# A change to a kernel

A Trainium2 kernel in raw Bass. Each change is traced through the code before it is run; then its result is given, and at the end why.

## The inputs

From the reference program:

~~~python
D_MODEL = 1024
BATCH = 1
SEQ = 256
DEPTH = 2
N_A_LAYERS = DEPTH // 2
N_B_LAYERS = DEPTH - N_A_LAYERS
D_SSM = D_MODEL
SSM_GROUP = 16
N_GROUPS = D_SSM // SSM_GROUP
STATE = 64
N_HEADS = 16
HEAD_DIM = 64
D_ATT = N_HEADS * HEAD_DIM
D_FF = 2816
CONV_W = 3
Q_BLOCK = 128
EPS = 1e-6
DT_MIN = 1e-3
DT_MAX = 1e-1
N_HEADS_A = 16
N_KV_A = 4
HEAD_DIM_A = 64
WINDOW = 128
N_HEADS_B = 8
KEY_DIM_B = 128
VAL_DIM_B = 128
CONV_K = 4
CHUNK = 64
NUM_BUCKETS = 32
MAX_DISTANCE = 128
DN_ALPHA = (2 * DEPTH) ** 0.25
DN_BETA = (8 * DEPTH) ** -0.25
LN_EPS = 1e-5
NORM_EPS = 1e-6
NEG_INF = -1e30
Q_A = N_HEADS_A * HEAD_DIM_A
KV_W = N_KV_A * HEAD_DIM_A
QK_B = N_HEADS_B * KEY_DIM_B
V_B = N_HEADS_B * VAL_DIM_B
CONV_CH = 2 * QK_B + V_B
SPLIT_SIZES = (Q_A, KV_W, KV_W, CONV_CH, N_HEADS_B, N_HEADS_B, V_B, 2 * D_MODEL)
N_IN = sum(SPLIT_SIZES)
SPLIT_POINTS = tuple(int(s) for s in np.cumsum(SPLIT_SIZES)[:-1])
_drawn_inputs = setup_inputs
def setup_inputs(seed=0):
    out = dict(first_inputs(seed))
    for name, value in second_inputs(seed + 1).items():
        if name != "x":
            out[name + "_2"] = value
    return out
def setup_inputs(seed=0):
    import zlib
    import numpy as np
    out = dict(_drawn_inputs(seed))
    spreads = {}
    factors = {'norm_mix': 5.139,
     'norm_ffn': 2.668,
     'norm_kv': 5.112,
     'norm_final': 2.723,
     'ssm_a_re': 8.0,
     'ssm_b_re': 3.231,
     'ssm_b_im': 3.204,
     'ssm_c_re': 3.255,
     'ssm_c_im': 3.207,
     'ffn_conv_b': 7.917,
     'dn_norm_g_2': 6.942,
     'sinks_2': 8.0,
     'rel_bias_2': 3.131}
    for name, (base, spread) in spreads.items():
        noise = np.random.default_rng([zlib.crc32(name.encode()), seed]).standard_normal(out[name].shape)
        drawn = base * np.exp(spread * noise) if base else spread * noise
        out[name] = __import__('jax').numpy.asarray(drawn.astype(out[name].dtype))
    for name, factor in factors.items():
        out[name] = (out[name] * factor).astype(out[name].dtype)
    return out
~~~

## The kernel

This version passes the check below. Parts that the changes do not touch are left out, as marked.

~~~python
import math
from contextlib import ExitStack
import numpy as np
import concourse.bass as bass
from concourse import mybir
F32 = mybir.dt.float32
F32R = mybir.dt.float32r
ALU = mybir.AluOpType
ACT = mybir.ActivationFunctionType
AX_X = mybir.AxisListType.X
P = 128
SEQ = 256
D = 1024
KT = D // P
# ... lines 15 to 17 left out
DEPTH = 2
# ... lines 19 to 23 left out
GROUPS, GH, ST = 64, 16, 64
PAIRS = GROUPS // 2
Q = 4
NC_ = SEQ // Q
A1, A4_, F0, A8_, A16, A32, POWERS = 0, 3, 4, 8, 9, 10, 11
RING = 4
HEADS, HD = 16, 64
# ... lines 31 to 33 left out
LEVELS = 7
N_IN = 7696
BUCKETS = 32
PK, PN = 4, 512
RAW, SPL = 2, 3
TRP = 4
# ... lines 40 to 46 left out
SIDE = CONV_COLS + 3
C_ID, C_LE, C_LT, C_GT, C_ONE = (i * P for i in range(5))
C_LVL = 5 * P
C_PAIR = C_LVL + LEVELS * P
C_NEGU = C_PAIR + 8
C_NEGL = C_NEGU + P
C_EPS = C_NEGL + P
C_SAME = C_EPS + 1
# ... lines 55 to 79 left out
def plan():
    panels, gemms = [], {}
    def add(name, w, index, ktiles, columns):
        cols = []
# ... lines 84 to 123 left out
def build(nc, T, out):
# ... lines 125 to 127 left out
    with es:
        def sb(name, shape, dt=F32, stack=es):
            return stack.enter_context(nc.sbuf_tensor(name, shape, dt))
        sems = {}
        def sem(name):
            if name not in sems:
                sems[name] = es.enter_context(nc.semaphore(name))
            return sems[name]
# ... lines 136 to 141 left out
        xn = sb("xn", [P, TT, D])
        cst = sb("cst", [P, N_CONST])
        cols = sb("cols", [P, 6, 104])
        bdw_hi = sb("bdw_hi", [P, DEPTH, KT, 16], F32R)
# ... lines 146 to 150 left out
        snk = sb("snk", [P, DEPTH, HEADS])
        dng = sb("dng", [P, DEPTH, DK])
        def const(at, n=P):
            return cst[:, at:at + n]
        ident = const(C_ID)
        gb = sb("gb", [P, 2, D])
        tb = sb("tb", [P, 2, SEQ])
        s1 = ExitStack()
        uT = sb("uT", [P, KT, SEQ], F32, s1)
        Bm = sb("Bm", [P, 4, 2, PAIRS, 32], F32, s1)
        bu = sb("bu", [P, 2, PAIRS, NC_], F32, s1)
# ... lines 162 to 172 stand in the diff
        BT = sb("BT", [P, RING, 4, 2, P], F32, s1a)
        s1a.close()
        s1b = ExitStack()
        CAm = sb("CAm", [P, RING, Q, 2, 4, 32], F32, s1b)
        s1b.close()
        s1.close()
# ... lines 179 to 194 stand in the diff
        hbuf = sb("hbuf", [P, 2, 2, SEQ], F32, s2)
        s2.close()
        s3 = ExitStack()
        kT = sb("kT", [P, KT, SEQ], F32, s3)
        qT = sb("qT", [P, KT, SEQ], F32, s3)
        vn_ = sb("vnat", [P, TT, D], F32, s3)
        SW = 3 * P
        zS = sb("zS", [P, HEADS, SW], F32, s3)
        spS = sb("spS", [P, HEADS, SW], F32, s3)
        s3.close()
# ... lines 205 to 233 left out
        acc = [es.enter_context(nc.psum_tensor(f"acc{i}", [P, 1024], F32)) for i in range(2)]
        trp = [es.enter_context(nc.psum_tensor(f"trp{i}", [P, 512], F32)) for i in range(TRP)]
        ftab_d = nc.dram_tensor("ftab_d", (HEADS, P, P), F32, kind="Internal").ap()
        raw_loaded = [sem(f"raw_loaded{i}") for i in range(RAW)]
        hi_ready, lo_ready, panel_used = sem("hi_ready"), sem("lo_ready"), sem("panel_used")
        acc_ready = sem("acc_ready")
        acc_freed = [sem("acc_freed0"), sem("acc_freed1")]
        use, filled = {}, {}
        n_use = n_fill = 0
        def uses(name, count, gemm=None):
            nonlocal n_use, n_fill
            use[name] = n_use
            for j in range(count):
                if gemm:
                    filled[n_use] = (panel_used, gemms[gemm][j][-1] + 1)
                else:
                    n_fill += 1
                    filled[n_use] = (acc_ready, n_fill)
                n_use += 1
        def gemm_uses(name):
            uses(name, len(gemms[name]), name)
# ... lines 255 to 265 stand in the diff
                n_use += 2
            if f + RING < 8:
                uses(f"BT{f + RING}", 1)
        use["y"] = n_use
        n_use += 2
        gemm_uses("glu")
        gemm_uses("up0"), gemm_uses("down0")
        gemm_uses("kv")
        for half in range(2):
            gemm_uses(f"q{half}"), uses(f"z{half}", 4)
# ... lines 276 to 305 left out
        def y_tiles(f, n=1):
            return A4(use["y"] + f // 4)[:, f % 4:f % 4 + n]
        def wait_filled(eng, u):
            eng.wait_ge(*filled[u])
        def freed(u):
            return acc_freed[u % 2], 1
# ... lines 312 to 327 left out
        def gain_of(name):
            c0, c1 = cols[:, 0, :], cols[:, 1, :]
            if name.startswith("ln"):
                j, i = int(name[2]), int(name[4])
                at = (i * 3 + j) * 8
                return c0[:, 48 + at:48 + at + 8], c1[:, at:at + 8]
            at = {"mix0": 0, "mix1": 8, "ffn0": 16, "ffn1": 24, "kv": 32, "final": 96}[name]
# ... lines 335 to 345 left out
        def bc(ap, axis, n):
            a = ap.unsqueeze(axis)
            shape = list(a.shape)
            shape[axis] = n
            return a.to_broadcast(shape)
        class Steps:
# ... lines 352 to 356 left out
            def settle(self, but=0):
                self.eng.wait_ge(self.sem, self.n - but)
        def wait_evacuated(eng, u):
            eng.wait_ge(acc_freed[u % 2], u // 2 + 1)
        def rows_of(name):
            src = T[name]
            letters = " ".join("abcd"[:len(src.shape)])
            return src.rearrange(f"{letters} -> ({letters})").rearrange("(r c) -> r c", c=P)
        def parts_of_bu(f, k):
            if f % 2 == 0:
                return trp[k][:, 0:2 * NC_]
            return acc[(use[f"bu{f}"] + k // 2) % 2][:, k % 2 * 512:k % 2 * 512 + 2 * NC_]
        block = es.enter_context(nc.Block())
        @block.sync
        def _(sp):
            sp.dma_start(pn[:, 0, :], T["ssm_a_re"][0].rearrange("(k a) p -> k (a p)", a=2)).then_inc(sem("ssm_a_in"), 16)
# ... lines 373 to 384 stand in the diff
                sp.dma_start(row[:, :, 0, :], T["a_log_2"].partition_broadcast(P)).then_inc(sem("misc_in"), 16)
                sp.dma_start(row[:, :, 1, :], T["dt_bias_2"].partition_broadcast(P)).then_inc(sem("misc_in"), 16)
                sp.dma_start(snk[:, :, :], T["sinks_2"].partition_broadcast(P)).then_inc(sem("misc_in"), 16)
                sp.dma_start(dng[:, :, :], T["dn_norm_g_2"].partition_broadcast(P)).then_inc(sem("misc_in"), 16)
            for p, (w, index, k0, kt, (c0, c1)) in enumerate(panels):
                if p >= n_panels:
                    break
                src = T[w]
# ... lines 393 to 401 stand in the diff
                if p == SPL + 4:
                    sp.wait_ge(sem("CAm_ready"), 16)
                if p == SPL + 6:
                    sp.wait_ge(sem("E_ready"), 4)
                    sp.dma_start(cst[:, P:C_PAIR], T["const_masks"][:, P:C_PAIR]).then_inc(sem("masks_in"), 16)
                slot, half = raw[:, p % RAW, 0:kt, :], PN // 2
                if c1 == c0 + half:
                    sp.dma_start(slot, src[:, :, c0:c0 + PN]).then_inc(raw_loaded[p % RAW], 32)
                else:
                    sp.dma_start(slot[:, :, 0:half], src[:, :, c0:c0 + half]).then_inc(raw_loaded[p % RAW], 16)
                    sp.dma_start(slot[:, :, half:PN], src[:, :, c1:c1 + half]).then_inc(raw_loaded[p % RAW], 16)
            for t in range(TT):
                sp.wait_ge(sem("out_ready"), t + 1)
                sp.dma_start(out[0, t * P:t * P + P, :], x[:, t, :]).then_inc(sem("out_stored"), 16)
            sp.wait_ge(sem("out_stored"), 16 * TT)
        @block.gpsimd
        def _(pool):
# ... lines 419 to 421 left out
            def do(ins):
                step(ins)
                step.settle()
            for i, ((name, n, first),) in enumerate(COLUMN_TILES[2:], 2):
                pool.dma_start(stage[0:n, i, :], rows_of(name)[first:first + n, :]).then_inc(sem("conv_cols_in"), 16)
            nc.gpsimd.memset(Bm[0:ST, :, :, :, GH:32].rearrange("p l r k h -> p (l r k) h"), 0.0).then_inc(sem("Bm_cleared"), 1)
# ... lines 428 to 433 left out
            def load_gain(name):
                if name == "final":
                    pool.dma_start(gb[:, 0, :], T["norm_final"].partition_broadcast(P)).then_inc(sem("gain_in"), 32)
                else:
                    j, i = int(name[2]), int(name[4])
                    pool.dma_start(gb[:, 0, :], T["ln_g_2"][i, j].partition_broadcast(P)).then_inc(sem("gain_in"), 16)
                    pool.dma_start(gb[:, 1, :], T["ln_b_2"][i, j].partition_broadcast(P)).then_inc(sem("gain_in"), 16)
            def less_bias(name):
                bias = gain_of(name)[1]
                for g in range(4):
# ... lines 444 to 447 left out
                    ks = slice(2 * g, 2 * g + 2)
                    tt(hbuf[:, n % 2], xT_hi[:, ks, :].bitcast(F32), bc(bias[:, ks], 2, SEQ), ALU.subtract).then_inc(sem("less_bias"), 1)
            def natural(name):
# ... lines 451 to 460 left out
                pool.sem_inc(sem("xnat_ready"), 1)
# ... lines 462 to 466 left out
            for i in range(DEPTH):
# ... lines 468 to 473 left out
                tt(biasL[:, :, :], biasL[:, :, :], bc(const(C_NEGU), 1, HEADS), ALU.add).then_inc(sem("bias_ready"), 1)
                pool.wait_ge(sem("alo_ready"), 2 * (i + 1))
                for t in range(TT):
                    nc.gpsimd.tensor_copy(Ti[:, t], bc(ident, 1, DH)).then_inc(sem("Ti_init"), 1)
                for t in range(TT):
                    pool.wait_ge(sem("decay_exp"), 2 * (TT * i + t + 1))
                    tt(AT[:, t], AT[:, t], bc(const(C_LE), 1, DH), ALU.mult).then_inc(sem("decay_ready"), 1)
                    do(tt(L[:, t], L[:, t], bc(const(C_GT), 1, DH), ALU.mult))
                    tt(L[:, t], L[:, t], bc(sm[:, 0, t, :], 2, P), ALU.mult).then_inc(sem("decay_ready"), 1)
# ... lines 483 to 505 left out
        def _(act):
# ... lines 507 to 509 left out
            for i, parts in enumerate(COLUMN_TILES[:2]):
                at = 0
                for name, n in parts:
                    act.dma_start(stage[at:at + n, i, :], rows_of(name)[:n, :]).then_inc(sem("cols_in"), 16)
                    at += n
            act.dma_start(relb[:, :], T["rel_bias_2"]).then_inc(sem("buckets_in"), 16)
            act.dma_start(bsel[:, :], T["const_buckets"]).then_inc(sem("buckets_in"), 16)
            def split_hi(p):
                if p >= n_panels:
                    return
                act.wait_ge(raw_loaded[p % RAW], 32 * (p // RAW + 1))
                if p >= SPL:
                    act.wait_ge(panel_used, p - SPL + 1)
                kt = panels[p][3]
                A(w_hi[:, p % SPL, 0:kt, :], raw[:, p % RAW, 0:kt, :], ACT.Copy).then_inc(hi_ready, 1)
            def gemm(name, evacuate, after=None, columns=None):
                for j, ps in enumerate(gemms[name][:columns]):
                    for p in ps[:-1]:
                        split_hi(p + SPL)
                    evacuate(j, use[name] + j)
                    split_hi(ps[-1] + SPL)
                    if after:
                        after(j, use[name] + j)
# ... lines 533 to 535 left out
            def tsplit(name, gain=None, bias=None):
                for g in range(4):
# ... lines 538 to 540 left out
                    if gain is None:
                        A(xT_hi[:, 2 * g:2 * g + 2, :], tr, ACT.Copy).then_inc(sem("xhi_ready"), 2)
# ... lines 543 to 550 left out
            def ffn(f):
# ... lines 552 to 567 left out
                def hidden(j, u):
                    wait_evacuated(act, u)
                    A(hT_hi[:, 2 * j:2 * j + 2, :], hbuf[:, (f * 11 + j) % 2], ACT.Copy).then_inc(sem("hhi_ready"), 1)
# ... lines 571 to 575 left out
            A(par[:, 2, :], acc[u % 2][:, 2 * PAIRS:3 * PAIRS], ACT.Exp).then_inc(*freed(u))
            step.settle()
            act.sem_inc(sem("par_ready"), 1)
# ... lines 579 to 582 left out
            for i, parts in enumerate(COLUMN_TILES):
                n = sum(q[1] for q in parts)
                ins = A(cols[:, i, 0:n], acc[u % 2][:, i * P:i * P + n], ACT.Copy)
                if i < 5:
                    step(ins)
            step.settle()
            ins.then_inc(*freed(u))
            wait_evacuated(act, u)
            act.wait_ge(sem("angle_ready"), 1)
            A(par[:, 11, :], par[:, 4, :], ACT.Sin).then_inc(sem("trig_ready"), 1)
            A(par[:, 6, :], par[:, 4, :], ACT.Sin, scale=0.5).then_inc(sem("trig_ready"), 1)
            split_hi(0)
# ... lines 595 to 608 stand in the diff
                v = acc[u % 2][:, :].rearrange("p (f k a h) -> p f k a h", f=8, k=4, a=2)
                for a in range(2):
                    rows = slice(a * ST, a * ST + ST)
                    step(A(CT[rows, r].rearrange("p (f k) h -> p f k h", f=8), v[rows, :, :, a, :], ACT.Copy, scale=-1.0 if r else 1.0))
                step.settle()
                act.sem_inc(*freed(u))
            act.sem_inc(sem("CT_ready"), 1)
            u = use["ftab"]
            wait_filled(act, u)
# ... lines 618 to 625 stand in the diff
                if f >= RING:
                    act.wait_ge(sem("bu_filled"), 4 * (f - RING + 1))
                A(BT[:, f % RING].rearrange("p l r m -> p (l r m)"), acc[u % 2][:, :], ACT.Copy).then_inc(*freed(u))
            def driven(f):
                act.wait_ge(sem("bu_filled"), 4 * (f + 1))
                if f % 2 == 0:
                    for k in range(4):
                        A(bu[:, :, 4 * f + k, :], parts_of_bu(f, k).rearrange("p (r c) -> p r c", r=2), ACT.Copy).then_inc(sem("bu_copied"), 1)
                    return
                for h in range(2):
# ... lines 636 to 654 stand in the diff
                for a in range(2):
                    rows = slice(a * ST, a * ST + ST)
                    A(CAm[rows, f % RING, :, :, :, a * GH:a * GH + GH].rearrange("p j r k h -> p (j r) k h"),
                      CA[rows, :, :, 4 * f:4 * f + 4, :].rearrange("p j r k h -> p (j r) k h"), ACT.Copy).then_inc(sem("CAm_ready"), 1)
            for f in range(RING):
                step(A(CAm[:, f].rearrange("p j r k c -> p (j r) (k c)"), bc(ident, 1, 2 * Q), ACT.Copy, scale=0.0))
            step.settle()
            act.wait_ge(sem("CA_ready"), 1)
            for f in range(RING):
                cam(f)
            act.wait_ge(sem("ftab_stored"), 16)
            for q in range(4):
# ... lines 667 to 673 left out
                if q % 2:
                    ins.then_inc(*freed(use["y"] + q // 2))
# ... lines 676 to 679 left out
                A(xT_hi[:, 2 * q:2 * q + 2, :], tb[:, :, :], ACT.Copy).then_inc(sem("yhi_ready"), 1)
# ... lines 681 to 691 left out
            def kv(j, u):
# ... lines 693 to 697 left out
                ins.then_inc(*freed(u))
            gemm("kv", kv)
            tsplit("mix1", *gain_of("mix1"))
            for half in range(2):
                def queries(j, u):
                    wait_filled(act, u)
                    A(qT[:, 4 * half:4 * half + 4, :], A4(u), ACT.Copy, scale=HD ** -0.5).then_inc(*freed(u))
# ... lines 705 to 719 left out
            for j in range(2):
                u = use["oT"] + j
                wait_filled(act, u)
                A(xT_hi[:, 4 * j:4 * j + 4, :], A4(u), ACT.Copy).then_inc(sem("ohi_ready"), 1)
# ... lines 724 to 729 left out
            for i in range(DEPTH):
# ... lines 731 to 733 left out
                def win(j, u):
                    if j < CONV_COLS:
                        wait_filled(act, u)
                        for n in range(4):
                            c = 4 * j + n
                            A(qkT[:, c, :], A4(u)[:, n], ACT.Copy, scale=cols[:, 4 + i, 3 * CONV_T + c:3 * CONV_T + c + 1]).then_inc(sem("tap4_ready"), 1)
# ... lines 740 to 776 left out
                def gate_columns(j):
                    for t in range(TT):
                        if j < SIDE + 2:
                            to = sz[:, t, (j - SIDE) * PN:(j - SIDE + 1) * PN]
                        else:
                            g, c = divmod(j - SIDE - 2, 2)
                            to = gates[:, t, g, c * PN:(c + 1) * PN]
# ... lines 784 to 873 left out
        def _(dve):
            step = Steps(dve, "dve_steps")
            V_ = nc.vector
            def do(ins):
                step(ins)
                step.settle()
            def split_lo(p):
                if p >= n_panels:
                    return
                dve.wait_ge(hi_ready, p + 1)
                kt = panels[p][3]
                V_.tensor_tensor(w_lo[:, p % SPL, 0:kt, :], raw[:, p % RAW, 0:kt, :], w_hi[:, p % SPL, 0:kt, :].bitcast(F32),
                                 ALU.subtract).then_inc(lo_ready, 1)
            late = []
            def gemm(name, evacuate, after=None, hold=0, columns=None):
                last = gemms[name][:columns][-1][-1]
                for j, ps in enumerate(gemms[name][:columns]):
                    for p in ps[:-1]:
                        if p <= last - hold:
                            split_lo(p + SPL)
                    evacuate(j, use[name] + j)
                    if ps[-1] <= last - hold:
                        split_lo(ps[-1] + SPL)
                    if after:
                        after(j, use[name] + j)
                late.extend(range(last - hold + 1 + SPL, last + 1 + SPL))
# ... lines 900 to 936 left out
            def tsplit(name, gain=None, bias=None):
                for g in range(4):
# ... lines 939 to 941 left out
                    ks = slice(2 * g, 2 * g + 2)
# ... lines 943 to 953 left out
            def add_to_x(name, scale=None, nat=None):
# ... lines 955 to 959 left out
                def evacuate(j, u):
                    if j < len(gemms[name]) - 1:
# ... lines 962 to 964 left out
                        add(u, j, slice(0, TT)).then_inc(*freed(u))
# ... lines 966 to 972 left out
                    add(u, j, slice(1, TT)).then_inc(*freed(u))
# ... lines 974 to 976 left out
            def ffn(f, scale=None, nat=None):
                def gate(j, u):
# ... lines 979 to 988 left out
                    V_.tensor_tensor(h, h, A4(u)[:, 2:4], ALU.mult).then_inc(*freed(u))
# ... lines 990 to 999 left out
            V_.memset(Bm[ST:P, :, :, :, 0:GH].rearrange("p l r k h -> p (l r k) h"), 0.0).then_inc(sem("Bm_cleared"), 1)
# ... lines 1001 to 1003 left out
            dve.sem_inc(sem("mag_in"), 1)
# ... lines 1005 to 1009 left out
            dve.sem_inc(sem("angle_ready"), 1)
# ... lines 1011 to 1018 left out
            for t in range(TT):
                ts(xn[:, t, :], x[:, t, :], nrm[:, 3, t:t + 1], None, ALU.mult).then_inc(sem("xn_ready"), 1)
# ... lines 1021 to 1023 left out
            def powers(to, of, n, by):
                t1, t2 = (tmpv[:, i, 0:n * 2 * PAIRS].rearrange("p (n r k) -> p n r k", n=n, r=2) for i in range(2))
# ... lines 1026 to 1036 left out
            negated(A1, A1 + 1)
            step(tt(pr(4), pr(3), pr(0), ALU.mult))
            step(tt(pr(7), im, pr(1), ALU.mult))
            step(tt(pr(8), im, pr(0), ALU.mult))
            do(tt(pr(2), pr(3), pr(1), ALU.mult))
            step(tt(pr(4), pr(4), pr(7), ALU.add))
            do(tt(pr(8), pr(8), pr(2), ALU.subtract))
            step(tt(W[:, F0, 0, :], pr(4), pr(9), ALU.mult))
            do(tt(W[:, F0, 2, :], pr(8), pr(9), ALU.mult))
            negated(F0, F0 + 1)
# ... lines 1047 to 1055 stand in the diff
                step(tt(wide[0], b_n[:, :, :, :], bc(bc(W[:, F0 + lag, 0, :], 1, 2), 3, GH), ALU.mult))
                do(tt(wide[1], b_n[:, ::-1], bc(W[:, F0 + lag, 1:3, :], 3, GH), ALU.mult))
                for a in range(2):
# ... lines 1059 to 1121 stand in the diff
                ks = slice(2 * q, 2 * q + 2)
                V_.tensor_tensor(xT_lo[:, ks, :], tb[:, :, :], xT_hi[:, ks, :].bitcast(F32), ALU.subtract).then_inc(sem("ylo_ready"), 1)
            def glu(j, u):
                dve.wait_ge(sem("glu_gate"), j + 1)
                h = hbuf[:, j % 2]
                V_.tensor_tensor(h, h, A2(u)[:, :, 0:PN // 2], ALU.mult).then_inc(*freed(u))
                wait_evacuated(dve, u)
                xs = x[:, :, j * PN // 2:(j + 1) * PN // 2]
                V_.tensor_tensor(xs, xs, h, ALU.add).then_inc(sem("glu_added"), 1)
                if j % 2:
# ... lines 1132 to 1145 left out
            for i in range(4):
                half = i // 2
                if i % 2 == 0:
                    gemm(f"q{half}", lambda j, u: None)
                    for n in range(4):
# ... lines 1151 to 1154 left out
                        V_.tensor_copy(zS[:, hs, :], v).then_inc(*freed(u))
# ... lines 1156 to 1161 left out
                V_.tensor_tensor(diagonal(spS, hs), diagonal(spS, hs), bc(bc(const(C_LT), 1, 2), 1, 4), ALU.mult).then_inc(sem("sp_ready"), 1)
            for i in range(8):
# ... lines 1164 to 1167 left out
                V_.tensor_tensor(zS[:, hs, :], zS[:, hs, :], v, ALU.subtract).then_inc(*freed(u))
                wait_evacuated(dve, u)
                V_.tensor_copy(mv[:, 0, 0:1], zS[:, 2 * i, 0:1]).then_inc(sem("logw_ready"), 1)
            for i in range(8):
                hs = slice(2 * i, 2 * i + 2)
                dve.wait_ge(sem("wexp_ready"), i + 1)
                V_.tensor_tensor(diagonal(zS, hs), diagonal(zS, hs), bc(bc(const(C_LT), 1, 2), 1, 2), ALU.mult).then_inc(sem("w_ready"), 1)
            for j in range(2):
                u = use["oT"] + j
                dve.wait_ge(sem("ohi_ready"), j + 1)
                V_.tensor_tensor(xT_lo[:, 4 * j:4 * j + 4, :], A4(u), xT_hi[:, 4 * j:4 * j + 4, :].bitcast(F32), ALU.subtract).then_inc(*freed(u))
# ... lines 1179 to 1395 left out
        def _(pe):
            mm = nc.tensor.matmul
            def claim(u):
                if u >= 2:
                    pe.wait_ge(acc_freed[u % 2], u // 2)
                return acc[u % 2]
# ... lines 1402 to 1406 left out
            def features(name, j, u, src, n0=0, n1=4, ready=None):
                out = A4(u)
                claim(u)
                for i, p in enumerate(gemms[name][j]):
                    pe.wait_ge(lo_ready, p + 1)
                    _, _, k0, kt, _ = panels[p]
                    if ready and j == 0:
                        ready(k0, kt)
                    for n in range(n0, n1):
                        for k in range(kt):
                            c = slice(n * P, n * P + P)
                            w = (w_hi[:, p % SPL, k, c], w_lo[:, p % SPL, k, c])
                            a = (src[0][:, k0 + k, :], src[1][:, k0 + k, :])
                            ins = product(out[:, n], (w, a), i == 0 and k == 0 and n % 2 == 0, i == len(gemms[name][j]) - 1 and k == kt - 1)
                    if n1 == 4:
                        ins.then_inc(panel_used, 1)
                    else:
                        values(name, j, u, src, p, i)
# ... lines 1425 to 1453 left out
            xT, hT = (xT_hi, xT_lo), (hT_hi, hT_lo)
            def xT_ready(name):
                return lambda k0, kt: pe.wait_ge(sem("xlo_ready"), 8 * tsplits[name] + k0 + kt)
            def stay_warm(bank, n):
                for _ in range(n):
                    mm(bank[:, 0:512], ident, cst[:, 0:512], start=True, stop=True, skip_group_check=True)
            def turn(name, src, ready, value):
# ... lines 1461 to 1463 left out
                for g in range(4):
                    n = 4 * tsplits[name] + g
                    if n >= TRP:
                        pe.wait_ge(sem("xlo_ready"), 2 * (n - TRP + 1))
# ... lines 1468 to 1486 left out
            for h in range(2):
                ins = mm(a[h * ST:h * ST + ST, 2 * PAIRS:3 * PAIRS], pn[:, 2, h:h + 1].to_broadcast([PAIRS, ST]), cst[0:PAIRS, C_ID:C_ID + PAIRS],
                         start=True, stop=True, skip_group_check=True)
            ins.then_inc(acc_ready, 1)
            pe.wait_ge(sem("cols_in"), 16 * sum(len(t) for t in COLUMN_TILES[:2]))
            pe.wait_ge(sem("conv_cols_in"), 16 * len(COLUMN_TILES[2:]))
            a = claim(use["cols"])
            for i, parts in enumerate(COLUMN_TILES):
                n = sum(q[1] for q in parts)
                ins = nc.tensor.transpose(a[:, i * P:i * P + n], stage[0:n, i, :], cst[0:n, C_ID:C_ID + n])
# ... lines 1497 to 1502 stand in the diff
                for f in range(8):
                    ins = nc.tensor.transpose(a[:, f * P:f * P + P], c_n[:, r, f].rearrange("p a b -> p (a b)"), ident)
                ins.then_inc(acc_ready, 1)
# ... lines 1506 to 1514 stand in the diff
                        ins = nc.tensor.transpose(a[:, at:at + P], Bm[:, lag, r, 4 * f:4 * f + 4, :].rearrange("p k c -> p (k c)"), ident)
                ins.then_inc(acc_ready, 1)
            def driven(f):
                if f % 2:
                    claim(use[f"bu{f}"])
# ... lines 1520 to 1580 stand in the diff
                tokens("glu", j, use["glu"] + j, xT, lambda k0, kt: pe.wait_ge(sem("ylo_ready"), (k0 + kt) // 2))
            pe.wait_ge(sem("masks_in"), 32)
            turn_norm("ffn0")
            ffn(0, "ffn0")
            turn_norm("kv")
            for j in range(2):
                features("kv", j, use["kv"] + j, xT, ready=xT_ready("kv"))
            for j in range(2, 4):
                tokens("kv", j, use["kv"] + j, xT)
            turn_norm("kv", "mix1")
            for i in range(8):
# ... lines 1592 to 1598 left out
                for h in range(2):
                    rows = slice(HD * h, HD * h + HD)
                    mm(a[:, h * 512:h * 512 + SEQ], kT[rows, i, 0:P], qT[rows, i, :], start=True, stop=True, skip_group_check=True)
                    ins = mm(a[:, h * 512 + SEQ:h * 512 + SW], kT[rows, i, P:SEQ], qT[rows, i, P:SEQ], start=True, stop=True, skip_group_check=True)
                ins.then_inc(acc_ready, 1)
            stay_warm(claim(use["rem"]), 8)
            for i in range(8):
# ... lines 1606 to 1613 left out
                ins.then_inc(acc_ready, 1)
            for j in range(2):
# ... lines 1616 to 1625 left out
                ins.then_inc(acc_ready, 1)
# ... lines 1627 to 1633 left out
            for i in range(DEPTH):
# ... lines 1635 to 1643 left out
                pe.wait_ge(sem("bdw_ready"), 1)
# ... lines 1645 to 1650 left out
                ins.then_inc(acc_ready, 1)
                def scores(n):
                    u = use[f"s{i}_{n}"]
                    a = claim(u)
                    for h in range(2):
                        rows = slice(HD * h, HD * h + HD)
                        mm(a[:, h * 512:h * 512 + P], qaT[rows, n, 0:P], kaT[rows, n // 2, 0:P], start=True, stop=True, skip_group_check=True)
                        ins = mm(a[:, h * 512 + P:h * 512 + 3 * P], qaT[rows, n, P:SEQ], kaT[rows, n // 2, :], start=True, stop=True, skip_group_check=True)
                    ins.then_inc(acc_ready, 1)
# ... lines 1660 to 1667 left out
                def attend(n):
# ... lines 1669 to 1671 left out
                    for h in range(2):
                        rows = slice(HD * h, HD * h + HD)
# ... lines 1674 to 1721 left out
                def rows(u, src):
# ... lines 1723 to 1813 left out
~~~

## The check

Each version is built for the chip and then run in the instruction-level simulator with its race detector on. The run must end, and the outputs must be finite and agree with the reference within bounds. A version can fail by a data race, a semaphore race, a deadlock, NaN or inf, wrong values, a read of memory that it has not written, or a refusal by the build. The simulator fills memory that was never written with NaN and refuses most reads of bytes that still belong to an earlier tile.

## Change 1, to the kernel above

~~~diff
--- before.py
+++ after.py
@@ -162,11 +162,10 @@
         CT = sb("CT", [P, 2, PAIRS, GH], F32, s1)
         Kbd = sb("Kbd", [P, 2, Q, P], F32, s1)
         tmpv = sb("tmpv", [P, 2, 1024], F32, s1)
-        bsel = sb("bsel", [BUCKETS, P], F32, s1)
-        relb = sb("relb", [BUCKETS, HEADS], F32, s1)
+        Dsel = sb("Dsel", [P, 8, GH], F32, s1)
         s1c = ExitStack()
-        bdw = sb("bdw", [P, DEPTH, KT, 16], F32, s1c)
-        b_n = sb("b_n", [P, 2, PAIRS, GH], F32, s1c)
+        bsel = sb("bsel", [BUCKETS, P], F32, s1c)
+        relb = sb("relb", [BUCKETS, HEADS], F32, s1c)
         pn = sb("pn", [PAIRS, 3, P], F32, s1c)
         s1c.close()
         s1a = ExitStack()
@@ -179,16 +178,20 @@
         stage = uT[:, 0:3, :].rearrange("p a (b c) -> p (a b) c", c=P)
         c_n = gb[:, :, :].rearrange("p r (f d s) -> p r f d s", f=8, d=2)
         CA = raw[:, :, :, :].rearrange("p s k n -> p (s k n)").rearrange("p (j r k h) -> p j r k h", j=Q, r=2, h=GH)
-        E = Bm[:, 0:2].rearrange("p l r k c -> p (l r k c)").rearrange("p (r k c) -> p r k c", r=2, c=NC_)
+        E = Bm[:, 0:2].rearrange("p l r k c -> p (l r k c)").rearrange("p (r k q c) -> p r k q c", r=2, k=PAIRS, c=8)
+        bu_flat = bu[:, :, :, :].rearrange("p r k c -> p (r k c)")
+        b_n = bu_flat[:, 0:1024].rearrange("p (r k h) -> p r k h", r=2, h=GH)
+        bdw = bu_flat[:, 1024:1024 + DEPTH * KT * 16].rearrange("p (i k n) -> p i k n", i=DEPTH, n=16)
+        bq = bu[:, :, :, :].rearrange("p r k (q c) -> p r k q c", c=8)
         W = cst[:, P:P + POWERS * 4 * PAIRS].rearrange("p (q s k) -> p q s k", s=4, k=PAIRS)
         tb_flat = tb[:, :, :].rearrange("p a t -> p (a t)")
         par = tb_flat[:, 0:12 * PAIRS].rearrange("p (q k) -> p q k", k=PAIRS)
         ftab = tb_flat[0:HEADS, 12 * PAIRS:12 * PAIRS + P]
-        V1 = xn[:, :, :].rearrange("p t (k c) -> p t k c", c=NC_ // 2)
+        V1 = xn[:, :, :].rearrange("p t (k q c) -> p t k q c", q=4, c=8)
         gb_flat = gb[:, :, :].rearrange("p r d -> p (r d)")
-        V2 = gb_flat[:, 0:1024].rearrange("p (r k c) -> p r k c", r=2, c=NC_ // 4)
+        V2 = gb_flat[:, 0:1024].rearrange("p (r k q c) -> p r k q c", r=2, q=2, c=8)
         V3 = gb_flat[:, 1024:1536].rearrange("p (r k c) -> p r k c", r=2, c=NC_ // 8)
-        Dsel = gb_flat[:, 1536:1536 + 8 * GH].rearrange("p (f h) -> p f h", f=8)
+        lags = gb_flat[:, 1536:2048].rearrange("p (f l h) -> p f l h", f=8, l=Q)
         s2 = ExitStack()
         hT_hi = sb("hT_hi", [P, FT, SEQ], F32R, s2)
         hT_lo = sb("hT_lo", [P, FT, SEQ], F32R, s2)
@@ -255,11 +258,10 @@
         uses("par", 1)
         uses("cols", 1)
         gemm_uses("ssm_in0")
+        gemm_uses("ssm_in1")
         uses("CT", 2)
         uses("ftab", 1)
-        gemm_uses("ssm_in1")
-        for f in range(RING):
-            uses(f"BT{f}", 1)
+        uses("BT", 4)
         for f in range(8):
             if f % 2:
                 use[f"bu{f}"] = n_use
@@ -373,12 +375,13 @@
             sp.dma_start(pn[:, 1, :], T["ssm_a_im"][0].rearrange("(k a) p -> k (a p)", a=2)).then_inc(sem("ssm_a_in"), 16)
             sp.dma_start(pn[:, 2, 0:2], T["ssm_log_dt"][0].rearrange("(k a) -> k a", a=2)).then_inc(sem("ssm_a_in"), 16)
             sp.dma_start(x[:, :, :], T["x"][0].rearrange("(t p) d -> p t d", p=P)).then_inc(sem("x_in"), 16)
-            def mixer_parameters():
+            def input_map():
+                for r, name in enumerate(("ssm_b_re", "ssm_b_im")):
+                    sp.dma_start(b_n[:, r, :, :], T[name][0].rearrange("(k a) p h -> (a p) k h", a=2)).then_inc(sem("ssm_b_in"), 16)
+            def output_map():
                 for r, name in enumerate(("ssm_c_re", "ssm_c_im")):
                     for dup in range(2):
                         sp.dma_start(c_n[:, r, :, dup, :], T[name][0].rearrange("(f q) h p -> (q h) f p", q=8)).then_inc(sem("ssm_c_in"), 16)
-                for r, name in enumerate(("ssm_b_re", "ssm_b_im")):
-                    sp.dma_start(b_n[:, r, :, :], T[name][0].rearrange("(k a) p h -> (a p) k h", a=2)).then_inc(sem("ssm_b_in"), 16)
                 sp.dma_start(cst[:, C_PAIR:], T["const_masks"][:, C_PAIR:]).then_inc(sem("masks_in"), 16)
             def parameters():
                 sp.dma_start(bdw[:, :, :, :], T["w_in_2"][:, :, 4608:4624].rearrange("i (k p) n -> p i k n", p=P)).then_inc(sem("bdw_in"), 16)
@@ -393,9 +396,10 @@
                 for i in index:
                     src = src[i]
                 src = src[k0 * P:(k0 + kt) * P, :].rearrange("(k p) n -> p k n", p=P)
-                if p == 1:
-                    mixer_parameters()
-                if p == RAW:
+                if p == 2:
+                    input_map()
+                if p == 4:
+                    output_map()
                     parameters()
                 if p >= RAW:
                     sp.wait_ge(lo_ready, p - RAW + 1)
@@ -595,14 +599,14 @@
             tsplit("mix0", *gain_of("mix0"))
             for p in range(1, SPL):
                 split_hi(p)
-            act.wait_ge(sem("bdw_in"), 16)
-            A(bdw_hi[:, :, :, :], bdw[:, :, :, :], ACT.Copy).then_inc(sem("bdw_hi_ready"), 1)
             def ssm_in(j):
                 def evacuate(_, u):
                     wait_filled(act, u)
                     A(uT[:, 4 * j:4 * j + 4, :], A4(u), ACT.Copy).then_inc(*freed(u))
                 return evacuate
-            gemm("ssm_in0", ssm_in(0))
+            ssm_in(0)(0, use["ssm_in0"])
+            split_hi(3)
+            ssm_in(1)(0, use["ssm_in1"])
             for r in range(2):
                 u = use["CT"] + r
                 wait_filled(act, u)
@@ -618,8 +622,18 @@
             A(ftab, acc[u % 2][0:HEADS, 0:P], ACT.Copy).then_inc(*freed(u))
             wait_evacuated(act, u)
             act.dma_start(ftab_d, bc(ftab, 1, P)).then_inc(sem("ftab_stored"), 16)
-            gemm("ssm_in1", ssm_in(1))
-            act.wait_ge(sem("masks_in"), 16)
+            split_hi(4)
+            act.wait_ge(sem("bdw_in"), 16)
+            A(bdw_hi[:, :, :, :], bdw[:, :, :, :], ACT.Copy).then_inc(sem("bdw_hi_ready"), 1)
+            for lag in range(4):
+                u = use["BT"] + lag
+                wait_filled(act, u)
+                A(BT[:, :, lag], acc[u % 2][:, :].rearrange("p (f r m) -> p f r m", f=RING, r=2), ACT.Copy).then_inc(*freed(u))
+                if lag == 1:
+                    split_hi(5)
+            act.wait_ge(sem("bdw_ready"), 1)
+            act.wait_ge(sem("K_ready"), 4)
+            A(lags.rearrange("p f l h -> p (f l h)"), trp[0][:, :], ACT.Copy).then_inc(sem("lags_ready"), 1)
             def turned_inputs(f):
                 u = use[f"BT{f}"]
                 wait_filled(act, u)
@@ -636,19 +650,19 @@
                     u = use[f"bu{f}"] + h
                     v = acc[u % 2][:, :].rearrange("p (k n) -> p k n", k=2)[:, :, 0:2 * NC_].rearrange("p k (r c) -> p r k c", r=2)
                     A(bu[:, :, 4 * f + 2 * h:4 * f + 2 * h + 2, :], v, ACT.Copy).then_inc(*freed(u))
-            for f in range(RING):
-                turned_inputs(f)
             for f in range(8):
                 driven(f)
                 if f + RING < 8:
                     turned_inputs(f + RING)
-            for f in range(8):
-                act.wait_ge(sem("K_ready"), 4 * (f + 1))
-                if f >= 2:
-                    act.wait_ge(sem("within_done"), f - 1)
-                v = trp[f % TRP][:, 0:Q * GH].rearrange("p (l h) -> p l h", l=Q)
+                if f == 1:
+                    split_hi(6)
+            act.wait_ge(sem("masks_in"), 16)
+            act.wait_ge(sem("lags_ready"), 1)
+            for h in range(4):
+                if h:
+                    act.wait_ge(sem("within_done"), 2 * h)
                 for g in range(8):
-                    A(Kbd[:, f % 2, :, g * GH:g * GH + GH], v, ACT.Copy, scale=const(C_PAIR + g, 1)).then_inc(sem("Kbd_ready"), 1)
+                    A(Kbd[:, :, :, g * GH:g * GH + GH], lags[:, 2 * h:2 * h + 2], ACT.Copy, scale=const(C_PAIR + g, 1)).then_inc(sem("Kbd_ready"), 1)
             def cam(f):
                 if f >= RING:
                     act.wait_ge(sem("across_done"), 4 * (f - RING + 1))
@@ -1047,9 +1061,10 @@
             split_lo(0)
             tsplit("mix0", *gain_of("mix0"))
             powers(1, 0, 1, 0)
+            split_lo(1)
             powers(2, 0, 2, 1)
-            split_lo(1)
             powers(F0 + 1, 0, 3, F0)
+            split_lo(2)
             dve.wait_ge(sem("ssm_b_in"), 32)
             wide = [tmpv[:, i, :].rearrange("p (r k h) -> p r k h", r=2, h=GH) for i in range(2)]
             def input_rows(lag):
@@ -1059,63 +1074,71 @@
                     rows = slice(a * ST, a * ST + ST)
                     step(tt(Bm[rows, lag, :, :, a * GH:a * GH + GH], wide[0][rows], wide[1][rows], ALU.add))
                 step.settle()
+                dve.sem_inc(sem("Bm_ready"), 1)
             dve.wait_ge(sem("Bm_cleared"), 2)
             input_rows(0)
-            split_lo(2)
+            split_lo(3)
+            input_rows(1)
+            input_rows(2)
+            input_rows(3)
+            split_lo(4)
             dve.wait_ge(sem("bdw_hi_ready"), 1)
             V_.tensor_tensor(bdw_lo[:, :, :, :], bdw[:, :, :, :], bdw_hi[:, :, :, :].bitcast(F32), ALU.subtract).then_inc(sem("bdw_ready"), 1)
-            input_rows(1)
-            split_lo(3)
-            input_rows(2)
-            input_rows(3)
-            dve.sem_inc(sem("Bm_ready"), 1)
             powers(A8_, A4_, 1, A4_)
             powers(A16, A8_, 1, A8_)
             powers(A32, A16, 1, A16)
             dve.wait_ge(sem("masks_in"), 16)
-            wait_filled(dve, use["CT"] + 1)
             wait_evacuated(dve, use["cols"])
-            tt(Dsel, bc(const(C_SAME, GH), 1, 8), bc(cols[:, 0, 40:48], 2, GH), ALU.mult).then_inc(sem("Dsel_ready"), 1)
-            for p in range(4, SPL + 4):
-                split_lo(p)
+            tt(Dsel[:, :, :], bc(const(C_SAME, GH), 1, 8), bc(cols[:, 0, 40:48], 2, GH), ALU.mult).then_inc(sem("Dsel_ready"), 1)
+            split_lo(5)
+            split_lo(6)
             dve.wait_ge(sem("CT_ready"), 1)
-            for j in range(Q):
+            def output_rows(j):
                 step(tt(wide[0], CT[:, :, :, :], bc(bc(W[:, A1 + j, 0, :], 1, 2), 3, GH), ALU.mult))
                 do(tt(wide[1], CT[:, ::-1], bc(W[:, A1 + j, 2:4, :], 3, GH), ALU.mult))
                 do(tt(CA[:, j], wide[0], wide[1], ALU.add))
-            dve.sem_inc(sem("CA_ready"), 1)
             def advance(to, old, new, power, ks=slice(0, PAIRS)):
-                n, c = ks.stop - ks.start, to.shape[-1]
-                t1, t2 = (tmpv[:, i, 0:2 * n * c].rearrange("p (r k c) -> p r k c", r=2, c=c) for i in range(2))
-                step(tt(t1, old, bc(bc(W[:, power, 0, ks], 1, 2), 3, c), ALU.mult))
-                step(tt(t2, old[:, ::-1], bc(W[:, power, 1:3, ks], 3, c), ALU.mult))
-                step.settle(1)
+                n, c = ks.stop - ks.start, to.shape[-2] * 8
+                t1, t2 = (tmpv[:, i, 0:2 * n * c].rearrange("p (r k q c) -> p r k q c", r=2, k=n, c=8) for i in range(2))
+                q = c // 8
+                for r in range(2 if q > 1 else 1):
+                    rs = slice(r, r + 1) if q > 1 else slice(0, 2)
+                    shape = [P, rs.stop - rs.start, n, q, 8]
+                    step(tt(t1[:, rs], old[:, rs], bc(bc(bc(W[:, power, 0, ks], 1, shape[1]), 3, q), 4, 8), ALU.mult))
+                for r in range(2 if q > 1 else 1):
+                    rs = slice(r, r + 1) if q > 1 else slice(0, 2)
+                    other = old[:, 1 - r:2 - r] if q > 1 else old[:, ::-1]
+                    step(tt(t2[:, rs], other, bc(bc(W[:, power, 1:3, ks][:, rs], 3, q), 4, 8), ALU.mult))
+                step.settle(2 if q > 1 else 1)
                 do(tt(t1, t1, new, ALU.add))
                 do(tt(to, t1, t2, ALU.add))
             for g in range(4):
+                output_rows(g)
                 dve.wait_ge(sem("bu_copied"), 4 * (g + 1))
                 wait_evacuated(dve, use[f"bu{2 * g + 1}"])
                 wait_evacuated(dve, use[f"bu{2 * g + 1}"] + 1)
                 ks = slice(8 * g, 8 * g + 8)
-                advance(V1[:, :, ks, :], bu[:, :, ks, 0::2], bu[:, :, ks, 1::2], A4_, ks)
+                advance(V1[:, :, ks], bq[:, :, ks, 0::2], bq[:, :, ks, 1::2], A4_, ks)
+            dve.sem_inc(sem("CA_ready"), 1)
             advance(V2, V1[:, :, :, 0::2], V1[:, :, :, 1::2], A8_)
-            advance(V3, V2[:, :, :, 0::2], V2[:, :, :, 1::2], A16)
-            dve.wait_ge(sem("K_ready"), 32)
-            step(V_.memset(E[:, :, :, 0], 0.0))
-            do(V_.tensor_copy(E[:, :, :, 8], V3[:, :, :, 0]))
+            advance(V3.unsqueeze(3), V2[:, :, :, 0:1], V2[:, :, :, 1:2], A16)
+            dve.wait_ge(sem("K_ready"), 4)
+            wait_filled(dve, use["BT7"])
+            step(V_.memset(E[:, :, :, 0, 0], 0.0))
+            do(V_.tensor_copy(E[:, :, :, 0, 1], V3[:, :, :, 0]))
             t1, t2 = (tmpv[:, i, 0:2 * PAIRS].rearrange("p (r k) -> p r k", r=2) for i in range(2))
-            for c in range(2, NC_ // 8):
-                e = E[:, :, :, 8 * (c - 1)]
+            for c in range(2, 8):
+                e = E[:, :, :, 0, c - 1]
                 step(tt(t1, e, bc(W[:, A32, 0, :], 1, 2), ALU.mult))
                 step(tt(t2, e[:, ::-1], W[:, A32, 1:3, :], ALU.mult))
                 step.settle(1)
                 do(tt(t1, t1, V3[:, :, :, c - 1], ALU.add))
-                do(tt(E[:, :, :, 8 * c], t1, t2, ALU.add))
-            advance(E[:, :, :, 4::8], E[:, :, :, 0::8], V2[:, :, :, 0::2], A16)
+                do(tt(E[:, :, :, 0, c], t1, t2, ALU.add))
+            advance(E[:, :, :, 4:5], E[:, :, :, 0:1], V2[:, :, :, 0:1], A16)
             advance(E[:, :, :, 2::4], E[:, :, :, 0::4], V1[:, :, :, 0::2], A8_)
             for g in range(4):
                 ks = slice(8 * g, 8 * g + 8)
-                advance(E[:, :, ks, 1::2], E[:, :, ks, 0::2], bu[:, :, ks, 0::2], A4_, ks)
+                advance(E[:, :, ks, 1::2], E[:, :, ks, 0::2], bq[:, :, ks, 0::2], A4_, ks)
                 dve.sem_inc(sem("E_ready"), 1)
             for q in range(4):
                 dve.wait_ge(sem("yhi_ready"), q + 1)
@@ -1497,6 +1520,7 @@
             ins.then_inc(acc_ready, 1)
             turn_norm("mix0")
             features("ssm_in0", 0, use["ssm_in0"], xT, ready=xT_ready("mix0"))
+            features("ssm_in1", 0, use["ssm_in1"], xT)
             pe.wait_ge(sem("ssm_c_in"), 64)
             for r in range(2):
                 a = claim(use["CT"] + r)
@@ -1506,9 +1530,9 @@
             pe.wait_ge(sem("buckets_in"), 32)
             a = claim(use["ftab"])
             mm(a[0:HEADS, 0:P], relb[:, :], bsel[:, :], start=True, stop=True).then_inc(acc_ready, 1)
-            features("ssm_in1", 0, use["ssm_in1"], xT)
             def turned_inputs(f):
                 a = claim(use[f"BT{f}"])
+                stay_warm(a, 1)
                 for lag in range(4):
                     for r in range(2):
                         at = (2 * lag + r) * P
@@ -1520,61 +1544,67 @@
                     claim(use[f"bu{f}"] + 1)
                 elif f:
                     pe.wait_ge(sem("bu_copied"), 2 * f)
-                wait_evacuated(pe, use[f"BT{f}"])
+                wait_evacuated(pe, use["BT"] + 3 if f < RING else use[f"BT{f}"])
                 for lag in (3, 2, 1, 0):
                     for r in range(2):
                         for k in range(4):
                             rows = slice(32 * k, 32 * k + 32)
-                            ins = mm(parts_of_bu(f, k)[:, r * NC_:(r + 1) * NC_], BT[rows, f % RING, lag, r, :], uT[rows, f, 3 - lag::4],
+                            ins = mm(parts_of_bu(f, k)[:, r * NC_:(r + 1) * NC_], BT[rows, f % RING, lag, r, :], u_phases[rows, f, :, :, 3 - lag],
                                      start=lag == 3 and r == 0, stop=lag == 0, skip_group_check=True)
                             if lag == 0 and r == 1:
                                 ins.then_inc(sem("bu_filled"), 1)
-            pe.wait_ge(sem("Bm_ready"), 1)
-            for f in range(RING):
-                turned_inputs(f)
+            u_phases = uT[:, :, :].rearrange("p f (c q j) -> p f q c j", c=8, q=8)
+            def response(lag):
+                o = trp[0][:, :].rearrange("p (f l h) -> p f l h", f=8, l=Q)
+                for f in range(8):
+                    for r in range(2):
+                        for k in range(4):
+                            rows, pair = slice(32 * k, 32 * k + 32), 4 * f + k
+                            mm(o[rows, f, lag, :], Bm[:, lag, r, pair, :], CT[:, r, pair, :], start=lag == f == r == 0, stop=r == 1, skip_group_check=True)
+                    if lag == 3:
+                        for k in range(4):
+                            rows = slice(32 * k, 32 * k + 32)
+                            ins = mm(o[rows, f, 0, :], ident[:, rows], Dsel[:, f, :], start=False, stop=True, skip_group_check=True)
+                            if f == 7:
+                                ins.then_inc(sem("K_ready"), 1)
+            pe.wait_ge(sem("CT_ready"), 1)
+            for lag in range(4):
+                stay_warm(claim(use["BT"] + lag), 3)
+                pe.wait_ge(sem("Bm_ready"), lag + 1)
+                a = claim(use["BT"] + lag)
+                for f in range(RING):
+                    for r in range(2):
+                        at = (2 * f + r) * P
+                        ins = nc.tensor.transpose(a[:, at:at + P], Bm[:, lag, r, 4 * f:4 * f + 4, :].rearrange("p k c -> p (k c)"), ident)
+                ins.then_inc(acc_ready, 1)
+                if lag == 3:
+                    pe.wait_ge(sem("Dsel_ready"), 1)
+                response(lag)
             wait_evacuated(pe, use["ssm_in0"])
             wait_evacuated(pe, use["ssm_in1"])
+            pe.wait_ge(sem("lags_ready"), 1)
             for f in range(8):
                 driven(f)
                 if f + RING < 8:
                     turned_inputs(f + RING)
-            def response(f):
-                if f >= TRP:
-                    pe.wait_ge(sem("Kbd_ready"), 8 * (f - TRP + 1))
-                o = trp[f % TRP][:, 0:Q * GH].rearrange("p (l h) -> p l h", l=Q)
-                for lag in range(Q):
-                    for r in range(2):
-                        for k in range(4):
-                            rows, pair = slice(32 * k, 32 * k + 32), 4 * f + k
-                            mm(o[rows, lag, :], Bm[:, lag, r, pair, :], CT[:, r, pair, :], start=lag == 0 and r == 0, stop=r == 1, skip_group_check=True)
-                for k in range(4):
-                    rows = slice(32 * k, 32 * k + 32)
-                    mm(o[rows, 0, :], ident[:, rows], Dsel[:, f, :], start=False, stop=True, skip_group_check=True).then_inc(sem("K_ready"), 1)
-            pe.wait_ge(sem("CT_ready"), 1)
-            pe.wait_ge(sem("Dsel_ready"), 1)
-            pe.wait_ge(sem("bu_copied"), 16)
-            for f in range(TRP):
-                response(f)
             for f in range(8):
                 if f % 4 == 0:
                     claim(use["y"] + f // 4)
                 y = y_tiles(f)[:, 0].rearrange("p (c j) -> p c j", j=Q)
                 uc = uT[:, f, :].rearrange("p (c j) -> p c j", j=Q)
-                pe.wait_ge(sem("Kbd_ready"), 8 * (f + 1))
+                pe.wait_ge(sem("Kbd_ready"), 8 * (f // 2 + 1))
                 for j in range(Q):
                     ins = mm(y[:, :, j:Q], Kbd[:, f % 2, j, :], uc[:, :, 0:Q - j], start=j == 0 and f % 2 == 0, stop=False, skip_group_check=True)
                 ins.then_inc(sem("within_done"), 1)
-                if f < 8 - TRP:
-                    response(f + TRP)
             for f in range(8):
-                y = y_tiles(f)[:, 0].rearrange("p (c j) -> p c j", j=Q)
+                y = y_tiles(f)[:, 0].rearrange("p (c q j) -> p q c j", q=8, j=Q)
                 pe.wait_ge(sem("CAm_ready"), 2 * (f + 1))
                 pe.wait_ge(sem("E_ready"), f // 2 + 1)
                 for j in range(Q):
                     for r in range(2):
                         for k in range(4):
                             rows = slice(32 * k, 32 * k + 32)
-                            ins = mm(y[rows, :, j], CAm[:, f % RING, j, r, k, :], E[:, r, 4 * f + k, :], start=False, stop=r == 1, skip_group_check=True)
+                            ins = mm(y[rows, :, :, j], CAm[:, f % RING, j, r, k, :], E[:, r, 4 * f + k], start=False, stop=r == 1, skip_group_check=True)
                             if j == Q - 1 and r == 1:
                                 ins.then_inc(sem("across_done"), 1)
             for j in range(4):
~~~

### Trace

1. The diff by hunk.
- Allocation: `Dsel` becomes its own tile; `bsel`, `relb` join `pn` under `BT`; `bdw`, `b_n` leave `s1c`.
- Views: `b_n` and `bdw` alias `bu`; `E`, `V1`, `V2` and `bq` get a (q, c) split; `lags` takes `gb_flat[1536:2048]`.
- Uses: `ssm_in1` precedes `CT`; `BT` is one name with four uses.
- SP: `input_map` at p=2, `output_map` and `parameters` at p=4.
- ACT: open-coded `ssm_in`, `BT` evacuated per lag, new `lags` copy, `Kbd` in four pairs.
- DVE: `split_lo` order, `Bm_ready` per lag, `output_rows(g)` in the g loop, five-index `advance`, new wait on `BT7`.
- PE: `stay_warm` calls, `u_phases`, `response(lag)` into `trp[0]`, permuted y.

2. Space. `s1` loses 512+64 bytes and gains 512 for `Dsel`; `s1c` is far below the 16 KiB of `BT`. No growth. `BT` lies over `bsel`, `relb`, `pn`. ACT first writes `BT` after `wait_filled` of `BT`+0, and PE issued the `ftab` matmul before those transposes, so the reads are over.

3. Does `bu` as `b_n`/`bdw` get overwritten early? `bu` is 4096 words; `b_n` is 0:1024 (r=0, k 0..15), `bdw` is 1024:1280 (k 16..19). ACT writes `bu` after `bu_filled`; PE got there past `Bm_ready` 4, which follows `input_rows(3)`. For `bdw`, ACT has `act.wait_ge(sem("bdw_ready"), 1)`. Both are held.

4. Panels and deadlock. Panels 0,1 feed `ssm_in0`; 2,3 feed `ssm_in1`. ACT splits 0,1,2, evacuates in0, splits 3, evacuates in1, then 4, 5 (after lag 1), 6 (after f=1); `glu` starts with 4+3=7. DVE: 0,1,2, `input_rows(0)`, 3, rows 1..3, 4, then 5, 6. `split_lo(3)` needs `hi_ready` 4; `split_hi(3)` needs in0, which needs `lo_ready` 2. In1 needs `lo_ready` 4, already due. SP at p=4 needs `lo_ready` 3 only after issuing `output_map`. `Dsel_ready` precedes `split_lo(5)`, so PE at lag 3 is not held by panel 5. `split_lo(6)` waits for ACT's f=1, which needs `bu_filled` 8, lags and claims, none from later DVE code. No cycle in the printed lines. An early wait on `masks_in` in the omitted DVE lines cannot be excluded, but none is shown.

5. Accumulator numbering. par 0, cols 1, in0 2, in1 3, CT 4,5, ftab 6, BT 7..10, BT4 11, bu1 12,13, BT5 14, BT6 15, bu3 16,17, BT7 18, bu5 19,20, bu7 21,22, y 23,24. PE and ACT follow this order, and `acc_ready` fills follow it too. `wait_evacuated` on 10 covers lags 0..3 because the Trainium skill's PSUM page says the ScalarE queue is strict FIFO; lag 3 is the last of the four copies. The PE wait on `lags_ready`, a still later ACT copy, stands behind it.

6. `stay_warm` reads `cst[:, 0:512]`, hence `W` q=0..2, before `Bm_ready`. Who wrote those? `powers(1,...)` and `powers(2,0,2,1)` stand before `split_lo(2)`, and PE has waited for `lo_ready` 4 in `ssm_in1`. Later DVE powers go to q=8..10, columns 1152 and up. The masks DMA over these columns waits for `E_ready` 4, and DVE first does `wait_filled(dve, use["BT7"])`, after the last such read. The fill of slot s=3 is in omitted lines, but `output_rows` needs it anyway.

7. `response` bits. `start=lag == f == r == 0` is true once per k, i.e. once per quadrant of `trp[0]`. The Trainium skill's PSUM page says this clears the whole bank on that quadrant. Each later (f, lag) finds clear bits at r=0 and overwrites, then r=1 adds; `Dsel` adds onto lag 0. 8·4·16=512 words, one bank. Old `trp` contents were read before `xlo_ready` 8. `driven(0)` writes `trp[0]` only after `lags_ready`. The removed `bu_copied` 16 wait guarded the old response in `trp`; the next `trp` writer is after `E_ready` 4, itself after DVE's `bu_copied` 16.

8. `E` over `Bm[:, 0:2]`: the readers are `response` and the transposes through f=7. `K_ready` 4 and `BT7` filled close both.

9. Permutation. Token = 32c+4q+j, chunk 8c+q sits at column 8q+c. `V1` pairs q even/odd, `V2` four chunks, `V3[c]` eight. `E[0,c]` scans with `A32`; q=4 uses `A16` and `V2[0]`; q=2,6 use `A8_` and `V1[0::2]`; odd q use `A4_` and even `bq`. y is viewed as `p q c j`, matching `E[:, r, 4f+k]`. Values agree.

10. `advance` sizes: V1 slice 2·8·32=512, V2 2·32·16=1024, E odd 512; `tmpv` holds 1024. With q>1, products run per r; `settle(2)` leaves just the two t2 products pending, and t1's add is settled before t2 is read. Operand rank: products have a unit r, leaving n, q, 8. The adds have 2, n, q, 8, yet k and q coalesce: `bq[..., 1::2]` has q step 16 × 4 = k step 64; `V1[0::2]` 16×2=32; `E[2::4]` 32×2=64. So three free dims suffice for the three-dim patterns that the skill's DVE operands page gives `tensor_tensor`. Whether the builder coalesces is not printed; splitting r into a unit dim already presumes that it drops dims.

11. `CA` over `raw`: DVE writes `CA` after `split_lo(6)`, and `split_hi(6)` is done by `hi_ready` 7. SP holds panel 7 on `CAm_ready` 16. `CA_ready` follows all four `output_rows`. ACT zeroes `CAm` over `BT` after `bu_filled` 32.

12. `Kbd`: trip h covers f=2h and 2h+1; PE waits 8·(f//2+1): 8, 8, 16, ..., 32. For h=1 ACT waits `within_done` 2, for h=3 6. Slots f%2 match. `lags_ready` is waited on by ACT itself. `masks_in` 16 is met only by the first DMA, since SP reaches the second after `CAm_ready` 16.

13. `lags` in `gb`: `c_n` readers are over once `CT` is filled; V3 ends at 1536. ACT reads `lags` until h=3. Does the pool's `load_gain` overwrite `gb` sooner? Its first call and guard lie in omitted lines. A guard on `E_ready` alone would not cover ACT's last read; one taken from any later result would. That stays open.

14. Weighing: every printed order closes, without a certain fault. The riskiest new access is `lags` in `gb`, closed for its writer by `K_ready` 4 and open only against the unseen gain load; next is the rank of the adds. The riskiest alias with visible lines is `b_n` in `bu`, closed by the `Bm_ready` chain. The forecast is a pass, with a data race as the main alternative.

Verdict before the run: it passes the check (chance of passing: 73 in 100).

### Result

The version passed the check. It also gave the right result on a Trainium2 chip.

## Why change 1 passed

A near version failed with a data race:

~~~text
RaceCondition: Single-core race (core 0)
WRITE(BT) without proper synchronization with prior op READ(b_n) which is DVE instruction #72, but this WRITE is only synchronized with DVE instructions through #63.
Prior Instruction I-3424 : DVE TensorTensor out=[dt.float32@tmpv_set:[[2048, 128], [1, 1024]]] in=[dt.float32@b_n_set:[[1024, 128], [1, 1024]], dt.float32@cst_set+1024:[[1817, 128], [0, 2], [1, 32], [0, 16]]] op=AluOpType.mult  update:S[dve_steps]++1
Current Instruction I-1167 : ACT Activation wait:S[acc_ready]>=6 out=[dt.float32@BT_set:[[4096, 128], [1024, 4], [1, 256]]] in=[dt.float32@acc1_set:[[1024, 128], [1, 1024]], 0, 1, 0] func=ActivationFunctionType.Copy  update:S[acc_freed1]++1
~~~

From that version to this one:

~~~diff
--- before.py
+++ after.py
@@ -167,6 +167,4 @@
         bsel = sb("bsel", [BUCKETS, P], F32, s1c)
         relb = sb("relb", [BUCKETS, HEADS], F32, s1c)
-        bdw = sb("bdw", [P, DEPTH, KT, 16], F32, s1c)
-        b_n = sb("b_n", [P, 2, PAIRS, GH], F32, s1c)
         pn = sb("pn", [PAIRS, 3, P], F32, s1c)
         s1c.close()
@@ -182,4 +180,7 @@
         CA = raw[:, :, :, :].rearrange("p s k n -> p (s k n)").rearrange("p (j r k h) -> p j r k h", j=Q, r=2, h=GH)
         E = Bm[:, 0:2].rearrange("p l r k c -> p (l r k c)").rearrange("p (r k q c) -> p r k q c", r=2, k=PAIRS, c=8)
+        bu_flat = bu[:, :, :, :].rearrange("p r k c -> p (r k c)")
+        b_n = bu_flat[:, 0:1024].rearrange("p (r k h) -> p r k h", r=2, h=GH)
+        bdw = bu_flat[:, 1024:1024 + DEPTH * KT * 16].rearrange("p (i k n) -> p i k n", i=DEPTH, n=16)
         bq = bu[:, :, :, :].rearrange("p r k (q c) -> p r k q c", c=8)
         W = cst[:, P:P + POWERS * 4 * PAIRS].rearrange("p (q s k) -> p q s k", s=4, k=PAIRS)
@@ -631,4 +632,5 @@
                 if lag == 1:
                     split_hi(5)
+            act.wait_ge(sem("bdw_ready"), 1)
             act.wait_ge(sem("K_ready"), 4)
             A(lags.rearrange("p f l h -> p (f l h)"), trp[0][:, :], ACT.Copy).then_inc(sem("lags_ready"), 1)
@@ -1563,6 +1565,7 @@
                         for k in range(4):
                             rows = slice(32 * k, 32 * k + 32)
-                            mm(o[rows, f, 0, :], ident[:, rows], Dsel[:, f, :], start=False, stop=True, skip_group_check=True)
-                pe.sem_inc(sem("K_ready"), 1)
+                            ins = mm(o[rows, f, 0, :], ident[:, rows], Dsel[:, f, :], start=False, stop=True, skip_group_check=True)
+                            if f == 7:
+                                ins.then_inc(sem("K_ready"), 1)
             pe.wait_ge(sem("CT_ready"), 1)
             for lag in range(4):
~~~

The easiest break was the storage of `b_n`, which DVE still reads in `input_rows(1)` to `input_rows(3)` while PE and ACT already work on lag 0.

In the near version `bdw` and `b_n` stood in `s1c`, under `BT`. PE transposes lag 0 after `pe.wait_ge(sem("Bm_ready"), lag + 1)`, that is 1. ACT then needs only the fill that the message prints as `acc_ready>=6`: par 1, cols 2, CT 3 and 4, ftab 5, BT 6. That chain covers DVE through #63, while the `b_n` read is #72. The message names this pair.

Here `b_n = bu_flat[:, 0:1024]` lies in `bu`. The first later writer is ACT in `driven(0)`, behind `act.wait_ge(sem("bu_filled"), 4 * (f + 1))`. PE reaches those matmuls only past `Bm_ready` 4, and DVE raises that after `step.settle()` of `input_rows(3)`.

`bdw` sits at words 1024 to 1280, which is k 16 to 19 of r=0. `act.wait_ge(sem("bdw_ready"), 1)` holds ACT until DVE's read is done. Leaving that wait out here was not run.

The deciding rule comes from the message: a write needs a semaphore path from every earlier reader of the same bytes on another engine.

The trace in hindsight. The forecast was right. Step 3 decided it: it placed `b_n` and `bdw` in `bu` and closed both with `Bm_ready` 4 and `bdw_ready`; the first `BT` copy of the near version stood behind neither.



Step 5's order agrees with the message: BT+0 is use 7, in `acc1`, and fill 6.

Step 13 rested on left-out lines (`load_gain` against `lags`), and step 10 on a guess that the builder merges k and q. The passed check settles both: no race on `gb` in the simulator run and no operand refused by the build. Step 14 ranked `lags` as the riskiest access and `b_n` in `bu` as the riskiest alias with visible lines; the near failure was on `b_n` as well, but in its place under `BT`, which this version gave up. The chip run gave the right result, which does not by itself prove every ordering.

To carry over. When a change hands work on per lag instead of once at the end, check each buffer lying under the consumer's output: the first lag's semaphore does not cover the producer's input reads for the later lags.
